# A change to a kernel

A Trainium2 kernel in raw Bass. Each change is traced through the code before it is run; then its result is given, and at the end why.

## The inputs

From the reference program:

~~~python
D_MODEL = 1024
BATCH = 1
SEQ = 512
DEPTH = 1
GRID_W = 64
CTX_LEN = 256
D_MIX = D_MODEL
GLA_WIDTH = D_MIX // 2
GLA_HEADS = 4
GLA_DV = GLA_WIDTH // GLA_HEADS
GLA_DK = GLA_DV // 2
GLA_QK = GLA_HEADS * GLA_DK
GLA_LOWRANK = 16
GLA_TAU = 16.0
GLA_CHUNK = 64
SC_WIDTH = D_MIX - GLA_WIDTH
D_FF = 2816
EPS = 1e-6
COL_K = 0
COL_V = COL_K + GLA_QK
COL_AF = COL_V + GLA_WIDTH
COL_AB = COL_AF + GLA_LOWRANK
COL_Q = COL_AB + GLA_LOWRANK
COL_OG = COL_Q + GLA_QK
COL_SB = COL_OG + GLA_WIDTH
COL_SC = COL_SB + SC_WIDTH
COL_SX = COL_SC + SC_WIDTH
D_IN = COL_SX + SC_WIDTH
POOL_WINDOWS = (2, 4, 8, 16)
N_POOL_GROUPS = len(POOL_WINDOWS)
POOL_WIDTH = D_MODEL
POOL_GROUP = POOL_WIDTH // N_POOL_GROUPS
HEAD_DIM = 64
N_Q_HEADS = D_MODEL // HEAD_DIM
N_KV_HEADS = 2
GQA_GROUP = N_Q_HEADS // N_KV_HEADS
WINDOW = 128
BLOCK = 128
ROPE_DIM = HEAD_DIM // 4
ROPE_THETA = 500000.0
Q_WIDTH = N_Q_HEADS * HEAD_DIM
KV_WIDTH = N_KV_HEADS * HEAD_DIM
CONV_WIDTH = 3
def setup_inputs(seed=0):
    out = dict(first_inputs(seed))
    for name, value in second_inputs(seed + 1).items():
        if name != "x":
            out[name + "_2"] = value
    return out
def setup_inputs(seed=0):
    import zlib
    import numpy as np
    out = dict(_drawn_inputs(seed))
    spreads = {}
    factors = {'b_af': 3.888,
     'b_ab': 5.084,
     'g_head': 3.786,
     'b_sc': 8.0,
     'b_cf': 8.0,
     'attn_norm_2': 2.886,
     'b_gate_2': 3.86,
     'q_norm_2': 8.0,
     'k_norm_2': 8.0,
     'sinks_2': 52.571,
     'conv_b_2': 5.133,
     'ffn_norm_2': 3.351}
    for name, (base, spread) in spreads.items():
        noise = np.random.default_rng([zlib.crc32(name.encode()), seed]).standard_normal(out[name].shape)
        drawn = base * np.exp(spread * noise) if base else spread * noise
        out[name] = jnp.asarray(drawn.astype(out[name].dtype))
    for name, factor in factors.items():
        out[name] = (out[name] * factor).astype(out[name].dtype)
    return out
~~~

## The kernel

This version passes the check below. Parts that the changes do not touch are left out, as marked.

~~~python
import concourse.bass as bass
from concourse import mybir
from contextlib import ExitStack
import numpy as np
F32 = mybir.dt.float32
F32R = mybir.dt.float32r
I32 = mybir.dt.int32
ALU = mybir.AluOpType
ACT = mybir.ActivationFunctionType
AX = mybir.AxisListType
P = 128
D = 1024
T = 512
TC = 256
KT = D // P
EPS = 1e-6
GH, DK, DV = 4, 64, 128
TAU = 16.0
CHUNKS = T // P
ALL_CHUNKS = (T + TC) // P
FF = 2816
FT = FF // P
GRID = 64
ROWS = T // GRID
QH, HD = 16, 64
KV = 2
# ... lines 27 to 91 left out
class Order:
    def __init__(self, engine, semaphore):
        self.engine, self.semaphore, self.count, self.loop = engine, semaphore, 0, None
    def done(self, instruction):
# ... lines 96 to 104 left out
def build_program(nc, a, out):
# ... lines 106 to 123 left out
    small = sb("small", [P, 96])
# ... lines 125 to 154 left out
    M = {}
# ... lines 156 to 187 left out
    norm_sq, norm_acc, norm_root, norm_rinv, norm_t, g_e, g_z, g_att, g_qe, ada_acc_1, kd, v2, pt_sb, share = N.values()
    hc_hi, hc_lo, ys_hi, ys_lo, p1, p2, yg_hi, yg_lo = (M[k] for k in (
        "hc_hi", "hc_lo", "ys_hi", "ys_lo", "p1", "p2", "yg_hi", "yg_lo"))
    x_tok, v_tok, B, mo, G, og, SS, ctxT, k_ctx, s_tmp, oT, ada = (M[k] for k in (
# ... lines 192 to 198 left out
    ps = ctx.enter_context(nc.psum_tensor("ps", [P, 8, 512], F32))
# ... lines 200 to 211 left out
    STATE_ORDER = [CHUNKS, CHUNKS + 1, 0, 1, 2, 3]
# ... lines 213 to 218 left out
    def S(name):
        if name not in sems:
            sems[name] = ctx.enter_context(nc.semaphore(name))
        return sems[name]
    def columns(w, first):
        return lambda i: (w[0:D, bass.ds(first + P * i, P)].rearrange("(k p) m -> p k m", p=P), KT)
    def rows(w, first, n):
# ... lines 226 to 254 left out
    FIRST, at = {}, 0
    for name, n, _, _ in PHASES:
        FIRST[name] = at
# ... lines 258 to 280 left out
    def load_par_rows(engine, half):
        engine.wait_ge(S("rows_cleared"), 1)
        for name, first, n, src in PAR_LOADS[half::2]:
            r = PAR[name] + first
            engine.dma_start(par_rows[r % P:r % P + n, r // P, :], src).then_inc(S("par_loaded"), 16)
# ... lines 286 to 294 left out
    def down_ready(name, m):
        return S("units_done"), FIRST[name] + len(DOWN_PIECES) * (m + 1)
    OUT_GROUPS = [(0, 4, t, t) for t in range(BLOCKS)] + [(4, 7, t, t) for t in range(BLOCKS)] + [(7, 8, 0, BLOCKS - 1)]
# ... lines 298 to 304 stand in the diff
        return FIRST["gp_first"] + s if s < 2 else FIRST["gp_early"] + s - 2 if s < EARLY else FIRST["gp"] + s - EARLY
    def pool_unit(p):
        return FIRST["pool"] + p if p < 4 else FIRST["pool_late"] + p - 4
# ... lines 308 to 328 left out
    def _(sp):
        def load_unit(u, slot, source):
            src, n = source
            if not isinstance(u, int) or u >= 4:
                sp.wait_ge(S("lo_split"), u - 3)
            used = n * src.shape[-1]
            sp.dma_start(raw[:, slot, 0:used].rearrange("p (k m) -> p k m", k=n), src).then_inc(raw_loaded[slot], 16)
        for i, name in enumerate(("c", "c_ctx")):
            sp.dma_start(cond_rows[KT * i:KT * (i + 1), :], row(name)).then_inc(S("cond_loaded"), 16)
        for i in range(2):
            sp.dma_start(x_tok[:, 0:CHUNKS, 512 * i:512 * i + 512],
                         a["x"][:, 512 * i:512 * i + 512].rearrange("(t p) d -> p t d", p=P)).then_inc(S(f"x_loaded_{i}"), 16)
        load_par_rows(sp, 1)
        for i, n in enumerate(PAIR_ORDER):
# ... lines 343 to 348 left out
            elif i == 5:
                sp.dma_start(x_tok[:, CHUNKS:, :], a["ctx"].rearrange("(t p) d -> p t d", p=P)).then_inc(S("ctx_loaded"), 16)
# ... lines 351 to 387 left out
        for n, (k0, k1, t0, t1) in enumerate(OUT_GROUPS):
            sp.wait_ge(S("result_copied"), n + 1)
            cols = slice(k0 * P, k1 * P)
# ... lines 391 to 394 left out
    def _(pool):
        HEAD_COLUMNS = 16
        def split(u, slot, loads):
            pool.wait_ge(raw_loaded[slot], loads)
            if not isinstance(u, int) or u >= 2:
                pool.wait_ge(S("units_done"), u - 1)
# ... lines 401 to 431 left out
    def _(pe):
# ... lines 433 to 438 left out
        def channels(dst, slot, hi, lo, tiles=range(KT), first=0, last=KT - 1):
# ... lines 440 to 447 left out
        def two_units(u, i, banks, before=lambda at: None):
# ... lines 449 to 504 left out
        def turn_inputs(ns):
            for n in ns:
# ... lines 507 to 516 left out
                for r in range(4):
                    if n < 8:
                        src = x_tok[:, r, n * P:(n + 1) * P]
                    elif n < 10:
                        if r == 3:
                            continue
                        src = par_rows[:, 3 * (n - 8) + r, :]
                    else:
                        k = 2 * (n - 10) + r // 2
                        src = x_tok[:, CHUNKS + r % 2, k * P:(k + 1) * P]
# ... lines 527 to 603 left out
        for k in range(KT):
            pe.wait_ge(*h_done(1, k))
            for u, bank in ((0, 1), (1, 3)):
                mm = channels(ps[:, bank, 0:TC], u, hc_hi, hc_lo, [k])
                if k == KT - 1:
                    mm.then_inc(S("units_done"), 1)
# ... lines 610 to 615 left out
        channels(ps[:, 1, 0:TC], 0, hc_hi, hc_lo).then_inc(S("units_done"), 1)
# ... lines 617 to 620 left out
        for u in (3, 4):
            wait_unit(u)
            channels(ps[:, 3 + u, :], u % 2, h_hi, h_lo).then_inc(S("units_done"), 1)
            ada_sum(u - 3)
        pe.wait_ge(S("gate_min"), ALL_CHUNKS)
        for i in range(4):
            u = FIRST["v"] + i
            wait_unit(u)
            for kk in range(2):
                k = 2 * i + kk
                for t in range(ALL_CHUNKS):
                    if i == kk == 0 and t in (0, 4):
                        pe.wait_ge(S("proj_copied"), 4 if t == 0 else 12)
                    hi, lo, tt = (h_hi, h_lo, t) if t < CHUNKS else (hc_hi, hc_lo, t - CHUNKS)
                    mm = tokens(ps[:, 2 + t, :], u % 2, hi, lo, k, kk, 512, tt, k == 0, k == KT - 1)
                if kk == 1:
                    mm.then_inc(S("units_done"), 1)
# ... lines 638 to 640 left out
                    ada_sum({2: 2, 4: 3, 6: 4, 7: 5}[k])
        def branch(tile, part):
            n, half = part // 2, part % 2
            u = FIRST["branch"] + 4 * tile + n
# ... lines 645 to 651 stand in the diff
                    pe.wait_ge(S("mod_ready"), 2)
                elif n == 2:
                    pe.wait_ge(S("v_copied"), 2)
            mm = channels(ps[:, n, :], u % 2, h_hi, h_lo, range(4 * half, 4 * half + 4))
            if half:
                mm.then_inc(S("units_done"), 1)
        def turn_keys(n):
            pe.wait_ge(S("ke_ready"), n + 1)
            if n >= 2:
                pe.wait_ge(S("ket_copied"), n - 1)
# ... lines 662 to 664 left out
            mm.then_inc(S("ke_turned"), 1)
        def states(n, c):
            pe.wait_ge(S("ket_copied"), n + 1)
            if n >= 1:
                pe.wait_ge(S("state_read"), n)
# ... lines 670 to 673 left out
            mm.then_inc(S("state_mm"), 1)
        branch(0, 0)
        branch(0, 1)
        pe.wait_ge(S("v_copied"), ALL_CHUNKS)
        turn_keys(0)
        for n, c in enumerate(STATE_ORDER):
            if n + 1 < ALL_CHUNKS:
                turn_keys(n + 1)
            states(n, c)
            branch(0, n + 2)
        def level(c, n):
# ... lines 685 to 690 left out
            else:
                pe.wait_ge(S("state_read"), ALL_CHUNKS)
            for h in range(GH):
                for bank, at, half_at in ((4, 0, 1), (5, DK, 0)):
                    zh = z[at:at + DK, h, :]
# ... lines 696 to 698 left out
        def diagonal(c):
            if c >= 1:
                pe.wait_ge(S("head_scaled"), c)
            for h in range(GH):
                mm = nc.tensor.matmul(ps[:, 6, h * P:(h + 1) * P], p2[0:DK, h, c * P:(c + 1) * P],
                                      p1[0:DK, h, c * P:(c + 1) * P], start=True, stop=True)
            mm.then_inc(S("diag_mm"), 1)
# ... lines 706 to 712 stand in the diff
                mm = nc.tensor.matmul(ps[:, 6, cols], SS[:, c, cols], g_qe[:, cols], start=False, stop=True)
            mm.then_inc(S("outputs_mm"), 1)
        def head_sums(c):
            pe.wait_ge(S("o_squared"), c + 1)
            for h in range(GH):
                mm = nc.tensor.matmul(ps[:, 6, h:h + 1], c_sc[:, h * P:(h + 1) * P], const("head_mean"), start=True, stop=True)
            mm.then_inc(S("o_ss"), 1)
        def head_spread(c):
            pe.wait_ge(S("o_inverted"), c + 1)
            for h in range(GH):
# ... lines 723 to 753 stand in the diff
                    head_spread(c - 1)
                if n == 4:
                    diagonal(c)
            if c < CHUNKS - 1:
                branch(c + 1, 7)
            outputs(c)
        out_tile("out_s", 5, ys_hi, ys_lo, 0)
        head_sums(CHUNKS - 1)
        out_tile("out_s", 6, ys_hi, ys_lo, 0)
        head_spread(CHUNKS - 1)
        pe.wait_ge(S("head_scaled"), CHUNKS)
        out_tile("out_s", 7, ys_hi, ys_lo, 0)
        for m in range(KT):
            out_tile("out_g", m, yg_hi, yg_lo, 4)
# ... lines 768 to 771 left out
        def ffn(i, up, down, modulation, between):
            base, f = FT * i, FIRST[up]
            if i == 1:
                pe.wait_ge(*x_done(2, 3))
            for mm in two_units(f, modulation, (0, 1)):
                mm.then_inc(S("units_done"), 1)
            for r in (2, 3):
# ... lines 779 to 784 left out
                channels(ps[:, r, :], (f + r) % 2, h_hi, h_lo).then_inc(S("units_done"), 1)
            with pe.Fori(1, FT // 2) as turn:
                for r in range(4):
# ... lines 788 to 792 left out
                    channels(ps[:, r, :], (f + r) % 2, h_hi, h_lo).then_inc(S("units_done"), 1)
            g = FIRST[down]
            for m in range(KT):
                for i, (k0, n) in enumerate(DOWN_PIECES):
# ... lines 797 to 804 left out
                    mm.then_inc(S("units_done"), 1)
# ... lines 806 to 815 left out
        def token_units(name, n_k, width, bank, first_wait, after=lambda i: None):
            for i in range(KT // n_k):
# ... lines 818 to 825 left out
                mm.then_inc(S("units_done"), 1)
# ... lines 827 to 838 left out
        def gate_part(s, part):
# ... lines 840 to 847 left out
            if part == 2:
                mm.then_inc(S("units_done"), 1)
        def turn_heads(n):
# ... lines 851 to 854 left out
            for r in range(4):
                src = qkv[:, n // 2, (4 * (n % 2) + r) * P:(4 * (n % 2) + r + 1) * P] if n < 8 else \
# ... lines 857 to 896 left out
        def scores(s):
# ... lines 898 to 903 left out
            for i in range(4):
                h = 4 * g + i
                rows = slice((h % 2) * HD, (h % 2) * HD + HD)
                dst = ps[:, 2 + i % 2, (i // 2) * 256 + (0 if n else P):(i // 2) * 256 + 256]
# ... lines 908 to 987 left out
        def turn_result(n):
            k0, k1, t0, t1 = OUT_GROUPS[n]
# ... lines 990 to 1005 left out
    def _(act):
        order = Order(act, S("scalar_order"))
        def activate(*args, **kw):
            return nc.scalar.activation(*args, **kw)
        act.dma_start(cst[:, 0:P], a["consts"][:, 0:P]).then_inc(S("consts_loaded"), 16)
        act.dma_start(cst[:, P:], a["consts"][:, P:]).then_inc(S("consts_loaded"), 16)
        def square(k, m, src, wait, n=T):
            wait(m)
            acc, buffers = squares_of(k)
            dst = buffers[:, m % 2, 0:n]
# ... lines 1016 to 1022 left out
            elif m == 0:
                if k >= 2:
                    act.wait_ge(S("norm_ss"), k)
                dst = acc[:, 0:n]
            elif m >= 3:
                act.wait_ge(S("norm_added"), added(k, m - 2))
            activate(dst, src(m), ACT.Square).then_inc(S("norm_squared"), 1)
        def load_sqrt(i):
            activate(small[:, 82 + i:83 + i], const("one"), ACT.Sqrt).then_inc(S("sqrt_loaded"), 1)
# ... lines 1032 to 1037 left out
        def shifted(i, m, dst, shift, n=T):
            act.wait_ge(S("norm_scaled"), KT * i + m + 1)
            activate(dst[:, m, :], normed(m)[:, 0:n], ACT.Identity, bias=shift(m)).then_inc(S("h_hi_ready"), 1)
# ... lines 1041 to 1048 left out
        activate(cond[:, :, 0], cond_wide[:, :, 0], ACT.Copy).then_inc(S("cond_kept"), 1)
        load_par_rows(act, 0)
        def copy_row(i):
            act.wait_ge(S("ada_first_used"), 2 * i + 2 if i < 2 else i + 3)
            bank, first, end = ROW_PARTS[i]
            activate(v_tok[:, i, 0:end - first], ps[:, bank, first:end], ACT.Copy).then_inc(S("ada_rows"), 1)
# ... lines 1055 to 1064 left out
        for i in range(4):
            act.wait_ge(S("turned"), 11 + i)
            activate(ctxT[:, 2 * i:2 * i + 2, :].rearrange("p k t -> p (k t)"), ps[:, TURN_BANKS[10 + i], :], ACT.Copy).then_inc(S("ctx_turned"), 1)
# ... lines 1068 to 1083 left out
        def copy_k(j):
            act.wait_ge(S("units_done"), FIRST["k"] + j + 1)
            bank = 2 - 2 * j
            for i in range(2):
                activate(p2[0:DK, 2 * j + i, :], ps[i * DK:(i + 1) * DK, bank, :], ACT.Copy).then_inc(S("proj_copied"), 1)
                activate(k_ctx[0:DK, 2 * j + i, :], ps[i * DK:(i + 1) * DK, bank + 1, 0:TC], ACT.Copy).then_inc(S("proj_copied"), 1)
# ... lines 1090 to 1092 left out
        act.wait_ge(S("units_done"), FIRST["low"] + 1)
        activate(al[0:32, 0:T], ps[0:32, 0, :], ACT.Copy).then_inc(S("low_copied"), 1)
        activate(al[0:32, T:T + TC], ps[0:32, 1, 0:TC], ACT.Copy).then_inc(S("low_copied"), 1)
# ... lines 1096 to 1103 left out
        act.wait_ge(S("gate_abs"), ALL_CHUNKS)
        for f, kw in ((ACT.Exp, {"scale": -1.0}), (ACT.Ln, {"bias": const("one")})):
            for i in range(2):
                ins = activate(G[:, 3 * i:3 * i + 3, :], G[:, 3 * i:3 * i + 3, :], f, **kw)
                if f == ACT.Exp:
                    order.done(ins)
                else:
                    ins.then_inc(S("gate_log"), 1)
            order.wait()
        def copy_sums(n):
            c = STATE_ORDER[n]
            act.wait_ge(S("sums_mm"), n + 1)
            activate(B[:, :, c * P:(c + 1) * P], ps[:, 0, :].rearrange("p (h t) -> p h t", h=GH), ACT.Copy)\
                .then_inc(S("sums_copied"), 1)
        for j in range(2):
            act.wait_ge(S("units_done"), FIRST["q"] + j + 1)
            for i in range(2):
# ... lines 1121 to 1126 stand in the diff
            activate(e, e, ACT.Exp, scale=-1.0 / TAU).then_inc(S("ke_decay"), 1)
        for n in range(ALL_CHUNKS):
            copy_sums(n)
            if n == 2:
                key_decay(0)
                key_decay(1)
        act.wait_ge(S("units_done"), FIRST["v"] + 4)
# ... lines 1134 to 1149 stand in the diff
            act.wait_ge(S("offset_ready"), step + 1)
            e = g_e[:, step % 2, :].rearrange("p (g s t) -> p g s t", s=2, t=LEVELS[step % LV])
            if step:
                act.wait_ge(S("z_ready"), 2 * step)
            decay = ps[:, 7, :].rearrange("p (g s t) -> p g s t", s=2, t=LEVELS[step % LV])
            activate(decay[:, :, 1, :], e[:, :, 1, :], ACT.Exp, scale=const("sign")).then_inc(S("e_ready"), 1)
            activate(decay[:, :, 0, :], e[:, :, 0, :], ACT.Exp, scale=const("nsign")).then_inc(S("e_ready"), 1)
        def query_decay(c):
            if c == 0:
                act.wait_ge(S("state_mm"), ALL_CHUNKS)
            else:
                act.wait_ge(S("outputs_mm"), c)
# ... lines 1162 to 1184 stand in the diff
            activate(oT[:, :, c * P:(c + 1) * P], ps[:, 6, :].rearrange("p (h t) -> p h t", h=GH), ACT.Copy)\
# ... lines 1186 to 1192 stand in the diff
                .then_inc(S("o_squared"), 1)
# ... lines 1194 to 1200 stand in the diff
                if n == 0:
                    branch_in(c)
                    if c >= 1:
                        copy_output(c - 1)
                    branch_center(c)
                elif n == 1:
                    branch_hi(c)
                    if c >= 1:
                        head_square(c - 1)
                elif n == 2:
# ... lines 1211 to 1221 stand in the diff
                square(k, m, lambda m: ps[:, bank(m), :], wait)
                if k == 4 or m == KEPT:
                    activate(kept[:, m if k == 4 else 0, :], ps[:, bank(m), :], ACT.Copy).then_inc(S("mo_copied"), 1)
            root(k)
        def copy_rinv(k, dst):
            act.wait_ge(S("rinv_spread"), {2: 1, 5: 2, 6: 3}[k])
            activate(dst, ps[:, stat_bank(k), :], ACT.Copy).then_inc(S("rinv_ready"), 1)
        act.wait_ge(S("y_ready"), 8)
        post_squares(2, lambda m: act.wait_ge(*out_ready(m)), mo, lambda m: MIX_BANKS[m])
# ... lines 1231 to 1238 left out
        def ffn_pair(i, up, j, s, n):
            if i == 0:
                act.wait_ge(S("units_done"), j * 2 + (FIRST[up] + 1))
# ... lines 1242 to 1244 left out
            activate(f_acc[:, s, :], ps[:, 2 * s, :] if i == 0 else norm_t[:, s, :], ACT.Identity,
                     scale=column("w_cf_a", j + 4 * FT) if i == 0 else column("conv_w_2_b", j),
                     bias=column("b_cf" if i == 0 else "conv_b_2", j)).then_inc(S("centered"), 1)
            if i == 1:
                act.wait_ge(S("f_ready"), n + 1)
                act.wait_ge(S("up_scaled"), j * 2 + 2)
                activate(f_act[:, s, :], norm_sq[:, s, :], ACT.Identity, scale=column("conv_w_2_b", j + FT),
# ... lines 1252 to 1257 left out
            activate(f_hi[:, bass.ds(j, 1), :].rearrange("p a t -> p (a t)"), f_act[:, s, :], ACT.Copy).then_inc(S("f_hi_ready"), 1)
        def ffn(i, up):
            with act.Fori(0, FT // 2) as turn:
                activate(small[:, 84 + i:85 + i], const("one"), ACT.Silu).then_inc(S("silu_loaded"), 1)
# ... lines 1262 to 1271 left out
        activate(trig[:, 5, :], trig[:, 3, :], ACT.Sin, scale=-1.0, bias=const("half_pi")).then_inc(S("sines_ready"), 1)
        load_sqrt(0)
        post_squares(4, lambda m: act.wait_ge(*down_ready("down", m)), mo2, lambda m: (m + 7) % 8)
        for m in range(KT):
            act.wait_ge(*x_done(1, m))
            activate(h_hi[:, m, :], xT[:, m, :], ACT.Copy, scale=column("attn_norm_2", m)).then_inc(S("h_hi_ready"), 1)
        for m in range(KT):
            square(5, m, lambda m: xT[:, m, :], lambda m: act.wait_ge(*x_done(1, m)))
        def head_squares(i):
            cols = HEAD_PARTS[i]
            cols = slice(cols.start * HD, cols.stop * HD)
            for t in range(BLOCKS):
                act.wait_ge(S("qkv_copied"), 4 * i + t + 1 if i < 2 else 2 * t + 9)
                activate(squares2[:, t, cols], qkv[:, t, cols], ACT.Square).then_inc(S("qk_squared"), 1)
        def head_part_roots(i):
            act.wait_ge(S("qk_summed"), i + 1)
            act.wait_ge(S("head_eps_ready"), 1)
            for t in range(BLOCKS):
                v = small[:, t * NQK + HEAD_PARTS[i].start:t * NQK + HEAD_PARTS[i].stop]
                activate(v, v, ACT.Sqrt, bias=head_eps[:, t:t + 1], scale=1.0 / HD).then_inc(S("qk_rooted"), 1)
        for n, (name, cols) in enumerate((("q2a", slice(0, 512)), ("q2b", slice(512, 1024)))):
            act.wait_ge(S("units_done"), FIRST[name] + 4)
            for t in range(BLOCKS):
                activate(qkv[:, t, cols], ps[:, 4 * n + t, :], ACT.Copy).then_inc(S("qkv_copied"), 1)
# ... lines 1296 to 1301 left out
        act.wait_ge(S("units_done"), FIRST["kv2"] + 2)
        for t in range(BLOCKS):
            activate(qkv[:, t, 1024:1152], ps[:, t, 0:P], ACT.Copy).then_inc(S("qkv_copied"), 1)
            activate(v2[:, t, :], ps[:, t, P:2 * P], ACT.Copy, scale=token_rinv[:, 5, t:t + 1]).then_inc(S("qkv_copied"), 1)
        head_squares(2)
        head_part_roots(2)
        def pool_hi(p):
            act.wait_ge(S("pooled"), p + 1)
            g = p // 2
            activate(pl_hi[:, p, :], pw[:, 2 + (g + 1) % 2, :], ACT.Copy).then_inc(S("pl_hi_ready"), 1)
        def gate(s):
            act.wait_ge(S("gate_scaled"), s + 1)
            activate(ga[:, s % 8, :], ga[:, s % 8, :], ACT.Tanh, scale=0.5, bias=half_gate_bias[:, s:s + 1]).then_inc(S("gate_tanh"), 1)
# ... lines 1315 to 1396 left out
        for n, (k0, k1, t0, t1) in enumerate(OUT_GROUPS):
# ... lines 1398 to 1402 left out
    def _(dve):
        order = Order(dve, S("vector_order"))
        vec = nc.vector
# ... lines 1406 to 1409 left out
        def turned_out(n):
            dve.wait_ge(S("turned"), n + 1)
            bank = TURN_BANKS[n]
            if n < 8:
                dst, src = xT[:, n, :], ps[:, bank, :]
            else:
                dst, src = par[:, 3 * (n - 8) * P:3 * (n - 7) * P], ps[:, bank, 0:3 * P]
# ... lines 1417 to 1441 left out
        def low_part(i, m, hi, lo, shift, n=T):
# ... lines 1443 to 1447 left out
        def modulated(k, i, src, scale, shift, hi, lo, n=T):
# ... lines 1449 to 1468 left out
        for i in range(2):
            ins = vec.scalar_tensor_tensor(scale_in[:, i, :], mod[:, 8:16, i], 1.0, column("g_pre_mix", 0, KT), ALU.add, ALU.mult)
            if i == 0:
                order.done(ins)
        ins.then_inc(S("mod_ready"), 1)
# ... lines 1474 to 1478 left out
        def shift_pair(m):
            dve.wait_ge(S("ada_turned"), m // 2 + 2)
            add_bias(slice(m, m + 2), ROW_BANKS[2 + m // 2]).then_inc(S("shift_ready"), 1)
# ... lines 1482 to 1497 left out
        def ada_piece(n):
# ... lines 1499 to 1504 left out
            for kk in range(2):
                k = 2 * (n % 4) + kk
                w, s = place[:, kk, :], cond[:, k, 0:1]
                if k == 0:
                    ins = vec.tensor_scalar(acc, w, s, None, ALU.mult)
                else:
                    dve.wait_ge(S("ada_added"), 2 * n + kk)
                    ins = vec.scalar_tensor_tensor(acc, w, s, acc, ALU.mult, ALU.add)
                ins.then_inc(S("ada_added"), 1)
        def late_bias(chunks, bank):
            dve.wait_ge(S("ada_out"), chunks.stop)
            cols = slice(4 * chunks.start, 4 * chunks.stop)
# ... lines 1517 to 1524 left out
        def ffn_gate():
            late_bias(slice(6, 8), 0)
            order.done(vec.tensor_tensor(gate_out[:, 1, :], mod[:, 40:48, 0], column("g_post_ffn", 0, KT), ALU.mult))
            order.wait()
        for c in range(ALL_CHUNKS):
# ... lines 1530 to 1533 left out
        vec.tensor_copy(p1[DK:P, :, :], p2[0:DK, :, :]).then_inc(S("p_copied"), 1)
        vec.tensor_copy(k_ctx[DK:P, :, :], k_ctx[0:DK, :, :]).then_inc(S("p_copied"), 1)
# ... lines 1536 to 1538 left out
        dve.wait_ge(S("gate_min"), ALL_CHUNKS)
        for i in range(2):
            dve.wait_ge(S("gate_log"), i + 1)
            cs = slice(3 * i, 3 * i + 3)
            vec.tensor_tensor(G[:, cs, :], gate_min[:, cs, :], G[:, cs, :], ALU.subtract).then_inc(S("gate_done"), 1)
        dve.wait_ge(S("proj_copied"), 12)
        vec.tensor_copy(p2[DK:P, :, :], p1[0:DK, :, :]).then_inc(S("p_copied"), 1)
        Bc = B[:, :, :].rearrange("p h (c t) -> p h c t", t=P)
        def ends(cs):
            order.done(vec.tensor_copy(dec[0:DK, :, cs], Bc[0:DK, :, cs, P - 1]))
            order.done(vec.tensor_copy(dec[DK:P, :, cs], Bc[DK:P, :, cs, 0]))
            order.wait()
        def ke_offset(n, c):
            if n >= 2:
                dve.wait_ge(S("ke_ready"), n - 1)
            vec.tensor_tensor(g_e[:, n % 2, :].rearrange("p (h t) -> p h t", h=GH), Bc[:, :, c, :],
                              dec[:, :, c:c + 1].broadcast_to([P, GH, P]), ALU.subtract).then_inc(S("ke_offset"), 1)
        def ke(n, c):
            dve.wait_ge(S("ke_decay"), n + 1)
            if n >= 2:
                dve.wait_ge(S("ke_turned"), n - 1)
            e, z = (b[:, n % 2, :].rearrange("p (h t) -> p h t", h=GH) for b in (g_e, g_z))
            if c >= CHUNKS:
                ins = vec.tensor_tensor(z, e, k_ctx[:, :, (c - CHUNKS) * P:(c - CHUNKS + 1) * P], ALU.mult)
            else:
# ... lines 1564 to 1577 stand in the diff
        dve.wait_ge(S("sums_copied"), 2)
        ends(slice(CHUNKS, ALL_CHUNKS))
        ke_offset(0, STATE_ORDER[0])
        ke_offset(1, STATE_ORDER[1])
        ada_piece(EARLY_KEYS)
        ke(0, STATE_ORDER[0])
        ke(1, STATE_ORDER[1])
        for n in range(EARLY_KEYS + 1, DOWN_FIRST):
            ada_piece(n)
        dve.wait_ge(S("sums_copied"), ALL_CHUNKS)
        ends(slice(0, CHUNKS))
        late_modulation()
        for n, c in enumerate(STATE_ORDER):
            if 2 <= n + 1 < ALL_CHUNKS:
# ... lines 1592 to 1600 stand in the diff
            return t.rearrange("p (h b s t) -> p h b s t", h=GH, s=2, t=LEVELS[n])
        def offset(step):
            if step >= LV * CHUNKS:
                return
# ... lines 1605 to 1612 left out
        def decayed(step):
            c, n = step // LV, step % LV
            dve.wait_ge(S("e_ready"), 2 * step + 2)
            for side, src in ((1, p1), (0, p2)):
                vec.tensor_tensor(flat(g_z[:, step % 2, :], n)[:, :, :, side, :], flat(ps[:, 7, :], n)[:, :, :, side, :],
                                  view(src, c, n)[:, :, :, side, :], ALU.mult).then_inc(S("z_ready"), 1)
        def take(step):
# ... lines 1620 to 1623 left out
            elif c:
                dve.wait_ge(S("outputs_mm"), c)
            half = LEVELS[n]
            for bank, side in ((4, 1), (5, 0)):
                dst = flat(g_att[:, :], n)[:, :, :, side, :]
                src = ps[:, bank, 0:256].rearrange("p (h b t) -> p h b t", h=GH, t=half)
                if n == 0:
                    ins = vec.tensor_copy(dst, src)
                else:
                    m = masks[:, n - 1, :].rearrange("p (b s t) -> p b s t", s=2, t=half)[:, :, side, :]
                    ins = vec.copy_predicated(dst, m.unsqueeze(1).broadcast_to([P, GH, P // (2 * half), half]), src)
                ins.then_inc(S("att_taken"), 1)
# ... lines 1636 to 1639 left out
                                    masks[:, 6, :].unsqueeze(1).broadcast_to([P, GH, P]),
                                    ps[:, 6, :].rearrange("p (h t) -> p h t", h=GH)).then_inc(S("att_taken"), 1)
        def query_decayed(c):
            dve.wait_ge(S("qe_decay"), c + 1)
# ... lines 1644 to 1654 stand in the diff
            for tap, dst, src in ((0, acc[:, :, 1:], p[:, :, :-1]), (2, acc[:, :, :-1], p[:, :, 1:])):
                order.done(vec.scalar_tensor_tensor(dst, src, column("w_sc", 4 * tap + i), dst, ALU.mult, ALU.add))
                order.wait()
            vec.tensor_tensor(c_acc[:, :], c_acc[:, :], ps[:, 1, :], ALU.mult).then_inc(S("branch_dve"), 1)
        def branch_lo(i):
            dve.wait_ge(S("y_hi_ready"), i + 1)
            vec.tensor_tensor(ys_lo[:, i, :], c_acc[:, :], ys_hi[:, i, :].bitcast(F32), ALU.subtract).then_inc(S("y_ready"), 1)
        def head_invert(c):
            dve.wait_ge(S("o_rooted"), c + 1)
            vec.reciprocal(head_rinv[:, c, :], head_root[:, c, :]).then_inc(S("o_inverted"), 1)
        def head_scale(c):
            dve.wait_ge(S("o_spread"), c + 1)
# ... lines 1667 to 1695 stand in the diff
                step = LV * c + n
                if step:
                    decayed(step)
# ... lines 1699 to 1703 left out
                elif n == 1:
                    branch_taps(c)
                elif n == 2:
                    branch_lo(c)
                    if c >= 1:
                        head_invert(c - 1)
                elif n == 3:
# ... lines 1711 to 1726 stand in the diff
        def gated_residual(k, r, gate, mo_tile, hs):
            invert(k)
            dve.wait_ge(S("rinv_ready"), k + 1)
            dve.wait_ge(*h_done(hs, KT - 2))
            dve.wait_ge(*h_done(hs, KT - 1))
            for m in range(KT + 1):
                if m < KT:
                    if m >= 2:
                        dve.wait_ge(*x_done(r, m - 2))
                    src = mo_tile if m == KEPT else ps[:, MIX_BANKS[m], :]
                    vec.scalar_tensor_tensor(norm_t[:, m % 2, :], src, gate_out[:, gate, m:m + 1], norm_rinv[:, :],
                                             ALU.mult, ALU.mult).then_inc(S("branch_normed"), 1)
                if m % 2:
                    dve.wait_ge(S("branch_normed"), KT * r + m)
                    vec.tensor_tensor(xT[:, m - 1, :], xT[:, m - 1, :], norm_t[:, (m - 1) % 2, :], ALU.add)\
# ... lines 1742 to 1748 left out
        def ffn_pair(i, up, j, s, n):
            acc = f_acc[:, s, :]
            if i == 1:
                for half, dst in ((0, norm_t[:, s, :]), (1, norm_sq[:, s, :])):
                    dve.wait_ge(S("units_done"), j * 2 + (FIRST[up] + 1 + half))
                    vec.tensor_tensor(dst, ps[:, 2 * s + half, :], norm_rinv[:, :], ALU.mult).then_inc(S("up_scaled"), 1)
            dve.wait_ge(S("centered"), n + 1)
            if i == 0:
# ... lines 1757 to 1759 left out
                for dr, dc in taps:
                    cut = lambda d, n: (slice(max(0, 1 - d), n - max(0, d - 1)), slice(max(0, d - 1), n - max(0, 1 - d)))
# ... lines 1762 to 1764 left out
                    ins = vec.scalar_tensor_tensor(a2[:, ro, co], u[:, ri, ci], w, a2[:, ro, co], ALU.mult, ALU.add)
# ... lines 1766 to 1768 left out
                ins.then_inc(S("taps_done"), 1)
            else:
                for src, dst, first, sem in ((norm_t, acc, 0, "taps_done"), (norm_sq, f_act[:, s, :], FT, None)):
                    if first:
                        dve.wait_ge(S("centered_val"), n + 1 - FT)
                    for tap, d in ((1, 1), (0, 2)):
                        ins = vec.scalar_tensor_tensor(dst[:, d:], src[:, s, 0:T - d], column("conv_w_2_a", j + (tap * 2 * FT + first)),
                                                       dst[:, d:], ALU.mult, ALU.add)
                        if tap == 0 and sem:
                            ins.then_inc(S(sem), 1)
# ... lines 1779 to 1782 left out
            if i == 0:
                dve.wait_ge(S("units_done"), j * 2 + (FIRST[up] + 2))
# ... lines 1785 to 1869 left out
        for t in range(BLOCKS):
            kh = qkv[:, t, 1024:1152].rearrange("p (h e) -> p h e", e=HD)
            for i in range(2):
                ins = vec.tensor_copy(kd[:, t, :].rearrange("p (h i e) -> p h i e", h=KV, i=2)[:, :, i, :], kh)
# ... lines 1874 to 2029 left out
~~~

## The check

Each version is built for the chip and then run in the instruction-level simulator with its race detector on. The run must end, and the outputs must be finite and agree with the reference within bounds. A version can fail by a data race, a semaphore race, a deadlock, NaN or inf, wrong values, a read of memory that it has not written, or a refusal by the build. The simulator fills memory that was never written with NaN and refuses most reads of bytes that still belong to an earlier tile. The race detector takes semaphore waits and drains, with what follows from them, as order. Queue order serves between TensorE's matmuls and transposes, except in the row-tile case below; on another engine it does not order a compute instruction's write after an earlier compute instruction's read, whatever the distance. It also counts as data races, when nothing orders them, two engines on one PSUM bank and 32-partition quadrant, reads included; two matmuls from different row tiles of one tiling mode into one bank and quadrant; and two Pool instructions in which different Q7 cores both read or both write the same 16 partitions, the cores being counted from each operand's start partition. A wait on an engine's compute instruction covers its earlier compute instructions. Most reads of SBUF or PSUM bytes last written under another tensor's name are refused, padding included.

## Change 1, to the kernel above

~~~diff
--- before.py
+++ after.py
@@ -298,7 +298,7 @@
     OUT_BANKS = [7, 0, 1, 2, 3, 4, 5, 7, 0]
     def out_ready(m):
         return (S("units_done"), FIRST["out_g"] + m // 2 + 1) if m % 2 else (S("out_done"), m // 2 + 1)
-    MIX_BANKS = [0, 1, 2, 3, 7, 4, 5, 6]
+    MIX_BANKS = [0, 2, 3, 1, 7, 4, 5, 6]
     KEPT = MIX_BANKS.index(7)
     HEAD_PARTS = [slice(0, QH // 2), slice(QH // 2, QH), slice(QH, NQK)]
     def gate_unit(s):
@@ -645,7 +645,8 @@
             if half == 0:
                 wait_unit(u)
                 if tile >= 1:
-                    pe.wait_ge(S("branch_act" if n == 2 else "branch_dve"), (3 * tile, 3 * tile, 2 * tile, 3 * tile - 2)[n] - (n == 0))
+                    done = (("gated_og", tile), ("branch_dve", 2 * tile), ("branch_act", 2 * tile), ("branch_dve", 2 * tile - 1))[n]
+                    pe.wait_ge(S(done[0]), done[1])
                 elif n == 0:
                     pe.wait_ge(S("sums_copied"), ALL_CHUNKS)
                 elif n == 1:
@@ -706,7 +707,8 @@
         def outputs(c):
             pe.wait_ge(S("att_taken"), taken(LV * c + LV - 1))
             pe.wait_ge(S("qe_ready"), 2 * (c + 1))
-            pe.wait_ge(S("states_done"), CHUNKS)
+            pe.wait_ge(S("forward_done"), CHUNKS)
+            pe.wait_ge(S("backward_done"), CHUNKS)
             for h in range(GH):
                 cols = slice(h * P, (h + 1) * P)
                 nc.tensor.matmul(ps[:, 6, cols], v_tok[:, c, cols], g_att[:, cols], start=True, stop=False)
@@ -723,31 +725,37 @@
                 mm = nc.tensor.matmul(ps[:, 6, h * P:(h + 1) * P], head_rinv[:, c, h:h + 1].broadcast_to([P, P]),
                                       const("ident", P), start=True, stop=True)
             mm.then_inc(S("o_spread"), 1)
-        def out_tile(name, m, hi, lo, ready):
+        def out_tile(name, m, hi, lo, ready, ks=range(4)):
             u = FIRST[name] + m // 2
             first = name == "out_s"
-            if m % 2 == 0:
+            if m % 2 == 0 and ks[0] == 0:
                 wait_unit(u)
-            for k in range(4):
+            for k in ks:
                 if m == 0:
                     pe.wait_ge(S("y_ready"), ready + k + 1)
                 at = k * 256 + (m % 2) * P
                 mm = triple(ps[:, MIX_BANKS[m], :], w_hi[:, u % 2, at:at + P], w_lo[:, u % 2, at:at + P],
                             hi[:, k, :], lo[:, k, :], first and k == 0, not first and k == 3)
+            if ks[-1] < 3:
+                return
             if m % 2:
                 mm.then_inc(S("units_done"), 1)
             elif not first:
                 mm.then_inc(S("out_done"), 1)
+        MIX_EARLY = [[(0, 0, 3)], [(1, 0, 3)], [(2, 0, 3)], [(0, 3, 4), (1, 3, 4), (2, 3, 4)], [(3, 0, 2)], [(3, 2, 4)], [(4, 0, 4)]]
+        def mix_early(n):
+            free = {0: ("gated_og", CHUNKS), 1: ("branch_act", 2 * CHUNKS), 2: ("branch_dve", 2 * CHUNKS - 1), 3: ("branch_dve", 2 * CHUNKS)}
+            for m, k0, k1 in MIX_EARLY[n]:
+                if k0 == 0 and m in free:
+                    pe.wait_ge(S(free[m][0]), free[m][1])
+                out_tile("out_s", m, ys_hi, ys_lo, 0, range(k0, k1))
         for c in range(CHUNKS):
             for n in range(LV):
                 level(c, n)
                 if c < CHUNKS - 1:
                     branch(c + 1, n)
-                elif n >= 2:
-                    if n == 2:
-                        pe.wait_ge(S("branch_act"), 2 * CHUNKS)
-                        pe.wait_ge(S("branch_dve"), 3 * CHUNKS)
-                    out_tile("out_s", n - 2, ys_hi, ys_lo, 0)
+                else:
+                    mix_early(n)
                 if n == 1 and c >= 1:
                     head_sums(c - 1)
                 if n == 2 and c >= 1:
@@ -1121,6 +1129,9 @@
                 activate(p1[0:DK, 2 * j + i, :], ps[i * DK:(i + 1) * DK, 6 + j, :], ACT.Copy, scale=DK ** -0.5)\
                     .then_inc(S("proj_copied"), 1)
         act.wait_ge(S("gate_done"), 2)
+        def branch_tanh(i):
+            act.wait_ge(S("units_done"), FIRST["branch"] + 4 * i + 1)
+            activate(og[:, i, :], ps[:, 0, :], ACT.Tanh, scale=0.5).then_inc(S("branch_act"), 1)
         def key_decay(n):
             act.wait_ge(S("ke_offset"), n + 1)
             e = g_e[:, n % 2, :]
@@ -1134,16 +1145,28 @@
         act.wait_ge(S("ada_added"), 2 * DOWN_FIRST)
         for c in range(ALL_CHUNKS):
             activate(v_tok[:, c, :], ps[:, 2 + c, :], ACT.Copy).then_inc(S("v_copied"), 1)
+        def keep_state(n, c):
+            act.wait_ge(S("state_mm"), n + 1)
+            fwd = {4: s_tmp[0:DK, :], 5: SS[0:DK, 0, :], 0: SS[0:DK, 1, :], 1: SS[0:DK, 2, :], 2: SS[0:DK, 3, :]}
+            bwd = {5: s_tmp[DK:P, :], 4: SS[DK:P, 3, :], 3: SS[DK:P, 2, :], 2: SS[DK:P, 1, :], 1: SS[DK:P, 0, :]}
+            todo = ([(fwd[c], ps[0:DK, 5, :])] if c in fwd else []) + ([(bwd[c], ps[DK:P, 5, :])] if c in bwd else [])
+            for dst, src in todo:
+                ins = activate(dst, src, ACT.Copy)
+            ins.then_inc(S("state_read"), 1)
         for n in range(ALL_CHUNKS):
             if n >= 2:
                 key_decay(n)
-            if n == ALL_CHUNKS - 1:
+            if n == 2:
                 activate(small[:, 0:GH * ALL_CHUNKS].rearrange("p (h c) -> p h c", h=GH), dec[:, :, :], ACT.Exp,
                          scale=1.0 / TAU).then_inc(S("decay_ready"), 1)
+            if n >= 1:
+                keep_state(n - 1, STATE_ORDER[n - 1])
             act.wait_ge(S("ke_turned"), n + 1)
             if n >= 2:
                 act.wait_ge(S("state_mm"), n - 1)
             activate((g_qe, g_att)[n % 2][:, :], ps[:, 4 + 3 * (n % 2), :], ACT.Copy).then_inc(S("ket_copied"), 1)
+            if n == 3:
+                branch_tanh(0)
         def exp_level(step):
             if step >= LV * CHUNKS:
                 return
@@ -1162,23 +1185,20 @@
             activate(g_qe[:, :].rearrange("p (h t) -> p h t", h=GH), B[:, :, c * P:(c + 1) * P], ACT.Exp,
                      scale=1.0 / TAU).then_inc(S("qe_decay"), 1)
         def branch_in(i):
-            u = FIRST["branch"] + 4 * i
-            act.wait_ge(S("units_done"), u + 1)
-            activate(og[:, i, :], ps[:, 0, :], ACT.Tanh, scale=0.5).then_inc(S("branch_act"), 1)
-            act.wait_ge(S("units_done"), u + 3)
+            act.wait_ge(S("units_done"), FIRST["branch"] + 4 * i + 3)
             if i >= 1:
-                act.wait_ge(S("branch_dve"), 3 * i)
+                act.wait_ge(S("branch_dve"), 2 * i)
             if i >= 2:
                 act.wait_ge(S("o_ss"), i - 1)
             activate(c_sc[:, :], ps[:, 2, :], ACT.Copy).then_inc(S("branch_act"), 1)
         def branch_center(i):
-            act.wait_ge(S("branch_dve"), 3 * i + 1)
+            act.wait_ge(S("branch_dve"), 2 * i + 1)
             if i >= 1:
                 act.wait_ge(S("y_ready"), i)
             activate(c_acc[:, :], c_p[:, :], ACT.Identity, scale=column("w_sc", 4 + i), bias=column("b_sc", i))\
                 .then_inc(S("conv_center"), 1)
         def branch_hi(i):
-            act.wait_ge(S("branch_dve"), 3 * i + 3)
+            act.wait_ge(S("branch_dve"), 2 * i + 2)
             activate(ys_hi[:, i, :], c_acc[:, :], ACT.Copy).then_inc(S("y_hi_ready"), 1)
         def copy_output(c):
             act.wait_ge(S("outputs_mm"), c + 1)
@@ -1186,7 +1206,7 @@
                 .then_inc(S("o_copied"), 1)
         def head_square(c):
             act.wait_ge(S("o_copied"), c + 1)
-            act.wait_ge(S("branch_dve"), 3 * min(c + 1, CHUNKS - 1) + 1)
+            act.wait_ge(S("branch_dve"), 2 * min(c + 1, CHUNKS - 1) + 1)
             if c == CHUNKS - 1:
                 act.wait_ge(S("o_ss"), c)
             activate(c_sc[:, :].rearrange("p (h t) -> p h t", h=GH), oT[:, :, c * P:(c + 1) * P], ACT.Square)\
@@ -1194,7 +1214,9 @@
         def head_roots(c):
             act.wait_ge(S("o_ss"), c + 1)
             activate(head_root[:, c, :], ps[:, 6, 0:GH], ACT.Sqrt, bias=const("eps4")).then_inc(S("o_rooted"), 1)
+        act.wait_ge(S("ket_copied"), ALL_CHUNKS)
         exp_level(0)
+        keep_state(ALL_CHUNKS - 1, STATE_ORDER[-1])
         for c in range(CHUNKS):
             for n in range(LV):
                 exp_level(LV * c + n + 1)
@@ -1211,11 +1233,13 @@
                     query_decay(c)
                     if c >= 1:
                         head_roots(c - 1)
+                elif n == 4 and c < CHUNKS - 1:
+                    branch_tanh(c + 1)
         copy_output(CHUNKS - 1)
         head_square(CHUNKS - 1)
         head_roots(CHUNKS - 1)
         for h in range(GH):
-            act.wait_ge(S("head_gated"), 2)
+            act.wait_ge(S("head_gated"), CHUNKS)
             activate(yg_hi[:, h, :], oT[:, h, :], ACT.Copy).then_inc(S("y_hi_ready"), 1)
         def post_squares(k, wait, kept, bank):
             for m in range(KT):
@@ -1564,14 +1588,27 @@
                 vec.tensor_tensor(z[0:DK], e[0:DK], p2[0:DK, :, c * P:(c + 1) * P], ALU.mult)
                 ins = vec.tensor_tensor(z[DK:P], e[DK:P], p1[DK:P, :, c * P:(c + 1) * P], ALU.mult)
             ins.then_inc(S("ke_ready"), 1)
-        def keep_state(n, c):
-            dve.wait_ge(S("state_mm"), n + 1)
-            fwd = {4: s_tmp[0:DK, :], 5: SS[0:DK, 0, :], 0: SS[0:DK, 1, :], 1: SS[0:DK, 2, :], 2: SS[0:DK, 3, :]}
-            bwd = {5: s_tmp[DK:P, :], 4: SS[DK:P, 3, :], 3: SS[DK:P, 2, :], 2: SS[DK:P, 1, :], 1: SS[DK:P, 0, :]}
-            todo = ([(fwd[c], ps[0:DK, 5, :])] if c in fwd else []) + ([(bwd[c], ps[DK:P, 5, :])] if c in bwd else [])
-            for dst, src in todo:
-                ins = vec.tensor_copy(dst, src)
-            ins.then_inc(S("state_read"), 1)
+        def advance(rows, dst, src, c):
+            for h in range(GH):
+                cols = slice(h * P, (h + 1) * P)
+                ins = vec.scalar_tensor_tensor(dst[rows, cols], src[rows, cols],
+                                               small[rows, h * ALL_CHUNKS + c:h * ALL_CHUNKS + c + 1],
+                                               dst[rows, cols], ALU.mult, ALU.add)
+            return ins
+        def forward(n):
+            dve.wait_ge(S("decay_ready"), 1)
+            dve.wait_ge(S("state_read"), n + 2)
+            if n:
+                dve.wait_ge(S("forward_done"), n)
+            src, c = (SS[:, n - 1, :], n - 1) if n else (s_tmp, CHUNKS + 1)
+            advance(slice(0, DK), SS[:, n, :], src, c).then_inc(S("forward_done"), 1)
+        def backward(n):
+            m = CHUNKS - 1 - n
+            dve.wait_ge(S("state_read"), ALL_CHUNKS if n else 2)
+            if n:
+                dve.wait_ge(S("backward_done"), n)
+            src, c = (SS[:, m + 1, :], m + 1) if n else (s_tmp, CHUNKS)
+            advance(slice(DK, P), SS[:, m, :], src, c).then_inc(S("backward_done"), 1)
         for n in range(10, EARLY_KEYS):
             ada_piece(n)
         dve.wait_ge(S("p_copied"), 3)
@@ -1592,9 +1629,8 @@
                 ke_offset(n + 1, STATE_ORDER[n + 1])
             if n >= 2:
                 ke(n, c)
-            if n >= 1:
-                keep_state(n - 1, STATE_ORDER[n - 1])
-        keep_state(ALL_CHUNKS - 1, STATE_ORDER[-1])
+            if n >= 3:
+                forward(n - 3)
         def view(t, c, n):
             return t[:, :, c * P:(c + 1) * P].rearrange("p h (b s t) -> p h b s t", s=2, t=LEVELS[n])
         def flat(t, n):
@@ -1644,11 +1680,13 @@
             q = g_qe[:, :].rearrange("p (h t) -> p h t", h=GH)
             vec.tensor_tensor(q[0:DK], q[0:DK], p1[0:DK, :, c * P:(c + 1) * P], ALU.mult).then_inc(S("qe_ready"), 1)
             vec.tensor_tensor(q[DK:P], q[DK:P], p2[DK:P, :, c * P:(c + 1) * P], ALU.mult).then_inc(S("qe_ready"), 1)
+        def branch_gate(i):
+            dve.wait_ge(S("branch_act"), 2 * i + 1)
+            vec.scalar_tensor_tensor(og[:, i, :], og[:, i, :], 1.0, ps[:, 0, :], ALU.add, ALU.mult).then_inc(S("gated_og"), 1)
         def branch_product(i):
             dve.wait_ge(S("branch_act"), 2 * i + 2)
             dve.wait_ge(S("units_done"), FIRST["branch"] + 4 * i + 4)
             vec.tensor_tensor(c_p[:, :], c_sc[:, :], ps[:, 3, :], ALU.mult).then_inc(S("branch_dve"), 1)
-            vec.scalar_tensor_tensor(og[:, i, :], og[:, i, :], 1.0, ps[:, 0, :], ALU.add, ALU.mult).then_inc(S("branch_dve"), 1)
         def branch_taps(i):
             dve.wait_ge(S("conv_center"), i + 1)
             acc, p = (t[:, :].rearrange("p (r c) -> p r c", c=GRID) for t in (c_acc, c_p))
@@ -1667,29 +1705,18 @@
             o = oT[:, :, c * P:(c + 1) * P]
             vec.scalar_tensor_tensor(o, o, column("g_head"), ps[:, 6, :].rearrange("p (h t) -> p h t", h=GH), ALU.mult, ALU.mult)\
                 .then_inc(S("head_scaled"), 1)
-        def head_gate(last):
-            tok = slice(T - P, T) if last else slice(0, T - P)
-            dve.wait_ge(S("head_scaled"), CHUNKS if last else CHUNKS - 1)
-            if not last:
-                dve.wait_ge(S("branch_dve"), 3 * CHUNKS)
+        def head_gate(c):
+            tok = slice(c * P, (c + 1) * P)
+            dve.wait_ge(S("head_scaled"), c + 1)
+            dve.wait_ge(S("gated_og"), CHUNKS)
             vec.tensor_tensor(oT[:, :, tok], oT[:, :, tok], og[:, :, tok], ALU.mult).then_inc(S("head_gated"), 1)
-        dve.wait_ge(S("state_read"), ALL_CHUNKS)
+        dve.wait_ge(S("ke_ready"), ALL_CHUNKS)
         offset(0)
         offset(1)
+        branch_gate(0)
+        backward(0)
+        dve.wait_ge(S("ke_turned"), ALL_CHUNKS)
         decayed(0)
-        dve.wait_ge(S("decay_ready"), 1)
-        def advance(rows, dst, src, c):
-            for h in range(GH):
-                cols = slice(h * P, (h + 1) * P)
-                yield vec.scalar_tensor_tensor(dst[rows, cols], src[rows, cols],
-                                               small[rows, h * ALL_CHUNKS + c:h * ALL_CHUNKS + c + 1],
-                                               dst[rows, cols], ALU.mult, ALU.add)
-        up, down = slice(0, DK), slice(DK, P)
-        def advance_states(n):
-            steps = list(advance(up, SS[:, n, :], s_tmp if n == 0 else SS[:, n - 1, :], CHUNKS + 1 if n == 0 else n - 1))
-            m = CHUNKS - 1 - n
-            steps += advance(down, SS[:, m, :], s_tmp if n == 0 else SS[:, m + 1, :], CHUNKS if n == 0 else m + 1)
-            steps[-1].then_inc(S("states_done"), 1)
         dve.wait_ge(S("masks_loaded"), 16)
         for c in range(CHUNKS):
             for n in range(LV):
@@ -1711,16 +1738,18 @@
                     query_decayed(c)
                     if c >= 1:
                         head_scale(c - 1)
-                if c == 0 and 2 <= n < 2 + CHUNKS:
-                    if n > 2:
-                        dve.wait_ge(S("states_done"), n - 2)
-                    advance_states(n - 2)
-                if n == 5 and c == CHUNKS - 1:
-                    head_gate(False)
+                if c == 0 and n == 1:
+                    forward(CHUNKS - 1)
+                elif c == 0 and 2 <= n < 1 + CHUNKS:
+                    backward(n - 1)
+                if n == 5 and c < CHUNKS - 1:
+                    branch_gate(c + 1)
+                if c == CHUNKS - 1 and n in (2, 4, 5):
+                    head_gate((0, 1, 2)[(2, 4, 5).index(n)])
         take(LV * CHUNKS - 1)
         head_invert(CHUNKS - 1)
         head_scale(CHUNKS - 1)
-        head_gate(True)
+        head_gate(CHUNKS - 1)
         for h in range(GH):
             dve.wait_ge(S("y_hi_ready"), 5 + h)
             vec.tensor_tensor(yg_lo[:, h, :], oT[:, h, :], yg_hi[:, h, :].bitcast(F32), ALU.subtract).then_inc(S("y_ready"), 1)
~~~

### Trace

1. Inventory, in diff order.
- `MIX_BANKS` permutes banks 1, 2 and 3 over tiles 1 to 3.
- PE `branch` gets new waits on `gated_og`, `branch_dve` and `branch_act`.
- `outputs` waits on `forward_done` and `backward_done` instead of `states_done`.
- `out_tile` takes `ks`. `MIX_EARLY` spreads mix tiles 0 to 4 over c=3, n=0..6.
- ACT gains `branch_tanh` and `keep_state`. `decay_ready` moves to n==2.
- `branch_in`, `branch_center`, `branch_hi` and `head_square` are renumbered.
- ACT gets a `ket_copied` wait before `exp_level(0)`. The `head_gated` target becomes CHUNKS.
- DVE loses `keep_state` and gains `forward`, `backward`, `branch_gate` and a per-chunk `head_gate`. The `state_read` barrier becomes `ke_ready` plus `ke_turned`.

2. Do `MIX_BANKS` readers stay consistent? `KEPT` is still 4. `post_squares(2, ...)` and `gated_residual` index the same table. The FFN wait `x_done(2, 3)` covers the second mix's tiles 0..3. Second-mix writers in lines 908 to 987 are left out and are not guessed at.

3. Counter `branch_act`: `branch_tanh(i)` brings it to 2i+1 and `branch_in(i)` to 2i+2. The ACT order is tanh(0) in the key loop at n==3, in(0) at (0,0), tanh(1) at (0,4), in(1) at (1,0), up to in(3)=8. `branch_dve`: product(i) gives 2i+1 and taps(i) gives 2i+2. `gated_og` gives i+1.

4. Bank reuse for tile t of `branch`.
- Bank 0 waits `gated_og` t, which is gate(t-1). That gate itself waited for the tanh read.
- Bank 1 waits `branch_dve` 2t, the taps(t-1) product, its last reader.
- Bank 2 waits `branch_act` 2t, in(t-1).
- Bank 3 waits 2t-1, product(t-1).
For t=1 these are 1, 2, 2, 1; for t=3 they are 3, 6, 6, 5. Each names the right reader.

5. Does that chain cycle? PE (c,0) needs gate(c), issued before the loop for c=0 and at DVE (c-1,5) otherwise. Gate(c+1) at DVE (c,5) needs tanh(c+1) at ACT (c,4). That needs the first branch unit, finished by PE part 1 at (c,1). ACT (c,4) first runs `exp_level(7c+5)`, which needs `z_ready` 2(7c+5), raised by `decayed(7c+4)` at DVE (c,4). Every edge points backwards, so there is no cycle.

6. SBUF reuse around `c_sc`, `c_p` and `c_acc`. `branch_in(i)` waits `branch_dve` 2i (past product(i-1)) and `o_ss` i-1 for PE's read. `head_square(c')` waits 2·min(c'+1,3)+1, so product(c'+1) has read `c_sc`. Product(i) overwrites `c_p` after `branch_act` 2i+2; ACT issued that after center(i-1) and after waiting for taps(i-1), which covers both readers. Center waits 2i+1 and hi waits 2i+2, matching product and taps.

7. Key loop, ACT against PE. ACT at n: key_decay(n), keep_state(n-1), wait `ke_turned` n+1, copy. PE at n: turn_keys(n+1), then states(n) with `ket_copied` n+1 and `state_read` n.
- n=1: keep_state(0) needs `state_mm` 1. PE has turn_keys(1) first, needing `ke_ready` 2, set before the DVE loop.
- n=3: keep_state(2) needs `state_mm` 3. PE first needs turn_keys(3), hence ke(3), hence key_decay(3), which ACT issued earlier in this trip.
- n=5: the same with ke(5) and key_decay(5).
Had keep_state preceded key_decay this would hang; `if n >= 2: key_decay(n)` stands first.

8. Does DVE's `forward` block it? Trip 3: forward(0) needs `decay_ready` (ACT trip 2) and `state_read` 2 (ACT trip 2). Trip 5: forward(2) needs `state_read` 4, from ACT trip 4, whose key_decay(4) uses ke_offset(4), issued at DVE trip 3. Free to run.

9. Is `dec` complete when read at n==2? key_decay(2) waits `ke_offset` 3, issued by DVE after `ends(slice(0, CHUNKS))`. The completed wait covers both `ends` calls.

10. Recurrence values. `STATE_ORDER` is 4,5,0,1,2,3. forward(0) adds s_tmp (chunk 4) times decay 5 to SS[0]; forward(n) needs chunk n-1 at `state_read` n+2, giving 3, 4, 5 for n=1..3. backward(0) needs chunks 4 and 5, count 2; backward(1) needs chunk 3, count 6. Successors wait `forward_done` n or `backward_done` n. DVE c=0 issues forward(3) at n=1 and backward(1..3) at n=2..4, so both reach 4 before `outputs(0)` is needed. The two run on disjoint partition halves. The new ACT copies read PSUM bank 5 and write the same partitions in SBUF, legal operands.

11. The removed `state_read` barrier on DVE protected, among others, three things. `g_e`: `offset(0)` now follows `ke_ready` 6, after ke's reads. `g_z`: `decayed(0)` follows `ke_turned` 6, after PE's reads. `g_att`: lines 1620 to 1623 are left out, but level(0,0) on PE waits `state_read` 6, after states(5) in PE order, so any wait on that level's result orders take(0).

12. Bank 7 at `exp_level(0)`: PE's last write there is turn_keys(5), for which ACT waited, and ACT's own last read is closed by `act.wait_ge(S("ket_copied"), ALL_CHUNKS)`. Bank 5 is safe because level(0,0) waits for all six `state_read`. `query_decay(0)` rewriting `g_qe` has `state_mm` 6 and the same `ket_copied` wait.

13. Mix tiles at c=3.
- n=0: tile 0, k 0..2, bank 0, `gated_og` 4 and `y_ready` 1..3.
- n=1: tile 1, bank 2, `branch_act` 8.
- n=2: tile 2, bank 3, `branch_dve` 7; it calls `wait_unit` for the second unit in the other slot.
- n=3: k=3 of all three, tile 0 waiting `y_ready` 4, which DVE issues at (3,2), before decayed(24) that level(3,3) needs.
- n=4, 5: tile 3, bank 1, `branch_dve` 8.
- n=6: tile 4, bank 7.
Start is true only at k=0 and each tile owns its bank, so no partial sum is cleared. The first unit finishes at tile 1's k=3, the second at tile 3's; two slots suffice, and `units_done` rises in unit order.

14. Bank 7 for tile 4 has no entry in `free`. Lines 685 to 690, where level's `z_ready` wait would stand, are left out. The old schedule issued tile 4 at this same n=6 after level(3,6), and this edge is not altered. Level consumes z from decayed(27), whose reads are the last of bank 7; `exp_level(28)` returns.

15. `head_gate(0,1,2)` at DVE (3,2), (3,4), (3,5): head_scale(2) ran at (3,3), so `head_scaled` 3 is reachable, and `gated_og` 4 came at (2,5). ACT waits `head_gated` 4 for four increments. Chunk slices are disjoint, including from copy_output(3).

16. Earlier tanh writes `og[:, 0, :]` in the key loop at n==3. The declaration of `og` is left out; ACT has passed `ke_offset` 4 there, so DVE's late modulation is behind it.

17. Weighing: no printed line shows a race, a cycle or a wrong count. The riskiest new access is ACT's `exp_level(0)` write of bank 7 with the DVE barrier gone, closed by the `ket_copied` wait and `ke_turned`. What remains is the second mix's unseen use of banks. The forecast is a pass.

Verdict before the run: it passes the check (chance of passing: 83 in 100).

### Result

The version passed the check. It also gave the right result on a Trainium2 chip.

## Why change 1 passed

A near version failed with a data race:

~~~text
RaceCondition: Single-core race (core 0)
WRITE(g_e) without proper synchronization with prior op READ(g_e) which is DVE instruction #160, but this WRITE is only synchronized with DVE instructions through #159.
Prior Instruction I-7540 : DVE TensorTensor wait:S[ke_turned]>=4 out=[dt.float32@g_z_set+512:[[1024, 64], [1, 512]]] in=[dt.float32@g_e_set+512:[[1024, 64], [1, 512]], dt.float32@p2_set+384:[[2048, 64], [512, 4], [1, 128]]] op=AluOpType.mult 
[cut]
~~~

From that version to this one:

~~~diff
--- before.py
+++ after.py
@@ -1215,4 +1215,5 @@
             act.wait_ge(S("o_ss"), c + 1)
             activate(head_root[:, c, :], ps[:, 6, 0:GH], ACT.Sqrt, bias=const("eps4")).then_inc(S("o_rooted"), 1)
+        act.wait_ge(S("ket_copied"), ALL_CHUNKS)
         exp_level(0)
         keep_state(ALL_CHUNKS - 1, STATE_ORDER[-1])
@@ -1710,4 +1711,5 @@
             dve.wait_ge(S("gated_og"), CHUNKS)
             vec.tensor_tensor(oT[:, :, tok], oT[:, :, tok], og[:, :, tok], ALU.mult).then_inc(S("head_gated"), 1)
+        dve.wait_ge(S("ke_ready"), ALL_CHUNKS)
         offset(0)
         offset(1)
~~~

The change removes `dve.wait_ge(S("state_read"), ALL_CHUNKS)`, which stood before `offset(0)` and covered the last reads of `g_e`. The most fragile place is the reuse of `g_e` by the level offsets on the same engine. By the check's rule, queue order on the Vector engine does not order a write after an earlier read.

The near version lacks `dve.wait_ge(S("ke_ready"), ALL_CHUNKS)`. Its message names the first half of `ke(5, 3)`: it waits `ke_turned` >= 4, reads `g_e` at +512 (slot 1) and reads `p2` at +384 (chunk 3). The write is likely `offset(1)`, whose body is left out. The order that stops at #159 fits `forward(2)`, whose wait `forward_done` 2 reaches only the end of `forward(1)`, issued just before `ke(5, 3)`. Slot 0 was already covered: `forward(2)` also waits `state_read` 4, and PE runs `turn_keys(4)`, with `ke_ready` 5, before `states(3)`.

`ke_ready` is raised on the second half of `ke`, so a count of 6 covers both reads. The other added wait, on `ket_copied`, orders the write of bank 7 by `exp_level(0)` after ACT's own last copy out of that bank. That wait removed alone is not run.

The trace in hindsight. Step 11 decided it: it names `g_e` among the things the removed barrier protected and closes it with `ke_ready` 6, the very line the near version lacks. Step 12 closes bank 7 with `ket_copied`. Step 17 ranks that bank as riskiest, while the run shown failed on `g_e`. Steps 2, 11, 14 and 16 rest partly on left-out lines: the second mix's banks, `take`'s waits, `level`'s wait on z, and the declaration of `og`. The pass settles these for the check, and the right result on the chip supports it.

To carry over. When a broad wait in front of a reused buffer is replaced by narrower ones, list every earlier read it covered, including reads by the writing engine itself. Then find for each a wait whose count includes the last such read.
